# A change to a kernel

A Trainium2 kernel in raw Bass. Each change is traced through the code before it is run; then its result is given, and at the end why.

## The inputs

From the reference program:

~~~python
D_MODEL = 1024
BATCH = 1
SEQ = 512
DEPTH = 1
DEC_BATCH = 8
DEC_SEQ = 8
PAST_LEN = 2048
PAGE_SIZE = 128
A_HEADS = 4
A_KDIM = 128
A_VDIM = 128
A_WIDTH = A_HEADS * A_KDIM
A_CHUNK = 64
B_HEADS = 8
B_HEAD_DIM = 64
B_WIDTH = B_HEADS * B_HEAD_DIM
MOBA_BLOCK = 256
MOBA_TOPK = 3
MOBA_QBLOCK = 64
ROT_DIM = B_HEAD_DIM // 4
ROPE_THETA = 500000.0
N_GROUPS = 4
EXPERTS_PER_GROUP = 8
N_EXPERTS = N_GROUPS * EXPERTS_PER_GROUP
EXPERT_TOPK = 2
D_EXPERT = D_MODEL // 2
MOE_ROWS = 128
IN_WIDTH = 4 * A_WIDTH + 3 * B_WIDTH + 2 * D_MODEL
NORM_EPS = 1e-6
kernel_name = 'hybrid_hgrn2_moba_hmoe_step'
F32 = jnp.float32
_drawn_inputs = setup_inputs
def setup_inputs(seed: int = 0) -> dict:
    key = jax.random.key(seed)
    ks = jax.random.split(key, 32)
    n_pages = PAST_LEN // PAGE_SIZE
    n_pool = (DEC_BATCH * n_pages * 5) // 4
    nrm = lambda k, shape, s: jax.random.normal(k, shape, jnp.float32) * s
    return {
        'x_prompt': nrm(ks[0], (BATCH, SEQ, D_MODEL), 1.0),
        'x_sample': nrm(ks[1], (DEC_BATCH, DEC_SEQ, D_MODEL), 1.0),
        'c_prompt': nrm(ks[2], (BATCH, D_MODEL), 1.0),
        'c_sample': nrm(ks[3], (DEC_BATCH, D_MODEL), 1.0),
        'cache_k': nrm(ks[4], (DEPTH, n_pool, B_HEADS, PAGE_SIZE, B_HEAD_DIM), 1.0),
        'cache_v': nrm(ks[5], (DEPTH, n_pool, B_HEADS, PAGE_SIZE, B_HEAD_DIM), 1.0),
        'state_hgrn': nrm(ks[6], (DEPTH, DEC_BATCH, A_HEADS, A_KDIM, A_VDIM), 0.3),
        'page_table': jax.random.permutation(ks[7], n_pool)[:DEC_BATCH * n_pages]
                      .reshape(DEC_BATCH, n_pages).astype(jnp.int32),
        'w_ada': nrm(ks[8], (DEPTH, D_MODEL, 6 * D_MODEL), D_MODEL ** -0.5),
        'b_ada': nrm(ks[9], (DEPTH, 6 * D_MODEL), 0.01),
        'norm_mix': 1.0 + nrm(ks[10], (DEPTH, D_MODEL), 0.02),
        'norm_ffn': 1.0 + nrm(ks[11], (DEPTH, D_MODEL), 0.02),
        'w_in': nrm(ks[12], (DEPTH, D_MODEL, IN_WIDTH), D_MODEL ** -0.5),
        'hgrn_lb_logits': nrm(ks[13], (DEPTH + 1, A_WIDTH), 0.5),
        'hgrn_norm': 1.0 + nrm(ks[14], (DEPTH, A_VDIM), 0.02),
        'w_proj_a': nrm(ks[15], (DEPTH, A_WIDTH, D_MODEL), A_WIDTH ** -0.5),
        'w_proj_b': nrm(ks[16], (DEPTH, B_WIDTH, D_MODEL), B_WIDTH ** -0.5),
        'w_out': nrm(ks[17], (DEPTH, D_MODEL, D_MODEL), D_MODEL ** -0.5),
        'w_group': nrm(ks[18], (DEPTH, D_MODEL, N_GROUPS), D_MODEL ** -0.5),
        'b_group': nrm(ks[19], (DEPTH, N_GROUPS), 0.01),
        'w_expert_router': nrm(ks[20], (DEPTH, N_GROUPS, D_MODEL, EXPERTS_PER_GROUP), D_MODEL ** -0.5),
        'b_expert_router': nrm(ks[21], (DEPTH, N_GROUPS, EXPERTS_PER_GROUP), 0.01),
        'w_gate': nrm(ks[22], (DEPTH, N_EXPERTS, D_MODEL, D_EXPERT), D_MODEL ** -0.5),
        'w_up': nrm(ks[23], (DEPTH, N_EXPERTS, D_MODEL, D_EXPERT), D_MODEL ** -0.5),
        'w_down': nrm(ks[24], (DEPTH, N_EXPERTS, D_EXPERT, D_MODEL), D_EXPERT ** -0.5),
        'norm_final': 1.0 + nrm(ks[25], (D_MODEL,), 0.02),
    }
def setup_inputs(seed=0):
    import zlib
    import numpy as np
    out = dict(_drawn_inputs(seed))
    spreads = {}
    factors = {'b_expert_router': 7.419, 'norm_final': 21.558, 'hgrn_norm': 2.896, 'b_group': 3.455}
    for name, (base, spread) in spreads.items():
        noise = np.random.default_rng([zlib.crc32(name.encode()), seed]).standard_normal(out[name].shape)
        drawn = base * np.exp(spread * noise) if base else spread * noise
        out[name] = __import__('jax').numpy.asarray(drawn.astype(out[name].dtype))
    for name, factor in factors.items():
        out[name] = (out[name] * factor).astype(out[name].dtype)
    return out
~~~

## The kernel

This version passes the check below. Parts that the changes do not touch are left out, as marked.

~~~python
from contextlib import ExitStack
import concourse.bass as bass
from concourse import mybir
F32 = mybir.dt.float32
I32 = mybir.dt.int32
ALU = mybir.AluOpType
ACT = mybir.ActivationFunctionType
AX = mybir.AxisListType.X
P = 128
D = 1024
KD = D // P
SEQ = 512
NSEQ = 8
TS = 8
NSMP = NSEQ * TS
T = SEQ + NSMP
PT_ = SEQ // P
NT = PT_ + 1
NCOND = 1 + NSEQ
AH = 4
BH = 8
DH = 64
BLK = 256
NBLK = 8
# ... lines 25 to 28 left out
NE = NG * EPG
DE = 512
CAP = 96
ROWS = 32
# ... lines 33 to 39 left out
CHUNK = 4096
SAMPLE_PHASES = (("k", 0), ("k", 1), ("v", 0), ("k", 2), ("v", 1), ("k", 3), ("v", 2), ("v", 3))
IN_ORDER = (0, 1, 4, 5, 2, 3, 6)
LEVELS = (64, 32, 16, 8, 4, 2, 1)
NL = len(LEVELS)
# ... lines 45 to 51 stand in the diff
    _at += _n
NCONST = _at
KEPT = CONST["causal"][0]
ATTN = (KEPT, CONST["before"][0])
ROUTE = (ATTN[1], CONST["reset"][0])
def part(t, at, *dims):
    n = 1
    for d in dims:
        n *= d
    v = t[:, at:at + n]
    if len(dims) == 1:
        return v
    names = "abcde"[:len(dims)]
    return v.rearrange("p (" + " ".join(names) + ") -> p " + " ".join(names), **dict(zip(names, dims)))
def bass_hybrid_step(nc, x_prompt, x_sample, c_prompt, c_sample, cache_k, cache_v, state_hgrn, page_table,
# ... lines 67 to 71 left out
    with ExitStack() as ctx:
        def sb(name, cols, dt=F32):
            return ctx.enter_context(nc.sbuf_tensor(name, [P, cols], dt))
        def sem(name):
            return ctx.enter_context(nc.semaphore(name))
        ps = [ctx.enter_context(nc.psum_tensor(f"bank{i}", [P, 512], F32)) for i in range(8)]
        arena = sb("arena", 6 * CHUNK + 4608 + 5120 + 17408)
        ringA = 0
        SC = 4 * CHUNK
        HT = 6 * CHUNK
        XR = HT + 4608
        QF = XR + 5120
        AG = QF + 4608
        BQ = AG + 5120
        ring = [part(arena, ringA + s * CHUNK, CHUNK) for s in range(6)]
# ... lines 87 to 93 left out
        bq, bk, bv = bqkv
# ... lines 95 to 109 left out
        obT = part(arena, QF + 2304, AH, T)
        qT = part(arena, AG, 4, T)
        qT_odd = part(arena, XR + 1024, 4, SEQ)
        kT = part(arena, AG + 2304, 4, T)
# ... lines 114 to 132 stand in the diff
        gate1 = [part(arena, SC + 2304 + 1024 * i, D) for i in range(2)]
        xg = [part(arena, QF + 1024 * i, D) for i in range(2)]
# ... lines 135 to 143 left out
        C = {}
# ... lines 145 to 151 left out
        ident, ones, before = C["ident"], C["ones"], C["before"]
# ... lines 153 to 169 left out
        mx = sb("mx", 40)
        sm = sb("sm", 40)
        amx = part(arena, XR + 4480, 40)
        blk = sb("blk", 64)
# ... lines 174 to 177 left out
        pages = sb("pages", 128, I32)
# ... lines 179 to 186 left out
        def S_(*names):
            return [sem(n) for n in names]
        c_in, xin, lvl_in, wr_in, attn_in = S_(
            "consts_in", "x_in", "levels_in", "router_in", "attention_constants_in")
        fill = [sem(f"slot{s}_filled") for s in range(6)]
        used = [sem(f"slot{s}_used") for s in range(6)]
# ... lines 193 to 200 left out
        loads, where = [], {}
        for what, slot in zip(plan, slots):
# ... lines 203 to 209 left out
        in_mm, in_ev, zeroed = S_("in_proj_done", "in_proj_copied", "tails_zeroed")
# ... lines 211 to 217 left out
            "new_state_ready", "so_turned_copied")
        hs_r, hq_r, oa_r, oat_mm, oat_r = S_("o_squares", "o_std", "oa_ready", "oa_transposed", "oaT_ready")
# ... lines 220 to 233 stand in the diff
            "x2_ready", "x_again")
        h2b_mm, h2b_r, h2_out, lg_mm = S_("h2_turned", "h2_rows_ready", "h2_stored", "logits_and_ranks_done")
        rt_a, rt_b, rk_r, oh_r, tb_mm, tb_r = S_("route_max", "route_exp", "ranks_taken",
# ... lines 237 to 240 left out
        gu_mm = [sem(f"gate_up_done{i}") for i in range(2)]
        dn_mm = [sem(f"down_done{i}") for i in range(2)]
        gu_ev, hid_mm = S_("gate_up_copied", "gate_up_turned")
        g_in2 = [sem(f"gathered{i}") for i in range(2)]
        sc2 = [sem(f"scattered{i}") for i in range(2)]
        s0_in2 = [sem(f"state_in{i}") for i in range(2)]
        sn_out2 = [sem(f"state_out{i}") for i in range(2)]
        kv_out, g2_mm, g2_r = S_("kv_stored", "gate2_done", "gate2_ready")
        so2_mm, nrm = S_("so_turn_done", "norm_scale")
        yin = [sem(f"y_in{t}") for t in range(NT)]
# ... lines 251 to 265 stand in the diff
        fss = ssq
        msum = part(arena, BQ + 3392, NT, NE)
        slot1 = [part(arena, BQ + 3552 + 128 * i, 128) for i in range(2)]
# ... lines 269 to 288 left out
        for c, x in ((4, bq), (5, bk), (2, ai), (3, ag), (6, bv)):
            in_units += [(c, x[0:(P if t < PT_ else NSMP), t, :]) for t in range(NT)]
        in_bank = [u % 4 + (4 if u >= 16 else 0) for u in range(len(in_units))]
        EARLY, PRODUCTS = 19, AH * (NL + 1)
# ... lines 293 to 309 stand in the diff
        def src_x(t):
            return x_prompt[0, t * P:(t + 1) * P, :] if t < PT_ else x_sample.rearrange("n t d -> (n t) d")
# ... lines 312 to 316 left out
        def _(sp):
            sp.dma_start(cst[:, :], consts[:, 0:KEPT]).then_inc(c_in, 16)
            sp.dma_start(crow[0:1, :], c_prompt).then_inc(c_in, 16)
# ... lines 320 to 333 left out
            for what, slot, f, n in loads[2:]:
                if n:
                    sp.wait_ge(used[slot], n)
                if what[0] == "ada":
                    src = weights(w_ada[0][:, what[1] * 512:(what[1] + 1) * 512])
                    sp.dma_start(slot_view(slot, 8, 512), src).then_inc(fill[slot], 16)
                elif what[0] == "in":
                    src = weights(w_in[0][:, what[1] * 512:(what[1] + 1) * 512])
                    sp.dma_start(slot_view(slot, 8, 512), src).then_inc(fill[slot], 16)
                elif what[0] in ("pa", "pb"):
                    src = weights((w_proj_a if what[0] == "pa" else w_proj_b)[0])
                    sp.dma_start(slot_view(slot, 4, D), src).then_inc(fill[slot], 16)
                elif what[0] == "out":
# ... lines 347 to 353 stand in the diff
                    yield s_, w[0, bass.ds(e, 1)].rearrange("o (k p) n -> p (o k) n", p=P)
            for s_ in range(4):
                sp.wait_ge(used[s_], used0[s_])
            sp.wait_ge(bc_r, 4)
            sp.wait_ge(x2_r, NT)
            sp.wait_ge(ssq_r, 2 * NT)
            def job_load(par, e, done):
                for s_, src in job_weights(None, e, par):
                    if done is not None:
                        sp.wait_ge((gu_mm if s_ % 3 < 2 else dn_mm)[par], done * PASSES)
# ... lines 364 to 372 left out
            with sp.Fori(0, EXTRA) as i:
                with sp.If(njobs > i):
                    e0 = sp.value_load(ctl[0:1, bass.ds(i, 1)], min_val=0, max_val=NE - 1)
# ... lines 376 to 383 left out
        def _(g):
# ... lines 385 to 437 left out
            g.dma_start(s_prompt[0, 0].rearrange("h k v -> k h v"), stP).then_inc(kv_out, 16)
            g.wait_ge(oa_r, 1)
            g.memset(qT[64:128, :, 0:SEQ], 0.0).then_inc(zeroed, 1)
            g.drain()
            g.memset(qT_odd[0:64], 0.0).then_inc(zeroed, 1)
            g.drain()
# ... lines 444 to 453 stand in the diff
                for dst, x in ((k_prompt, bk), (v_prompt, bv)):
                    g.dma_start(dst[0, 0, :, t * P:(t + 1) * P, :].rearrange("h t d -> t h d"),
                                x[:, t, :].rearrange("p (h d) -> p h d", d=DH)).then_inc(kv_out, 16)
            for n in range(NSEQ):
                for dst, x in ((k_sample, bk), (v_sample, bv)):
                    g.dma_start(dst[0, n].rearrange("h t d -> t h d"),
                                x[8 * n:8 * n + 8, PT_, :].rearrange("p (h d) -> p h d", d=DH)).then_inc(kv_out, 16)
            g.wait_ge(ot_r, 4)
# ... lines 462 to 523 left out
        def _(act):
# ... lines 525 to 610 left out
            for u in range(2 * NT):
# ... lines 612 to 615 left out
                src = ps[2 + u % 2][:, 0:4 * r].rearrange("p (k t) -> p k t", t=r)
# ... lines 617 to 621 left out
            for u in range(PT_ * BH):
# ... lines 623 to 626 left out
                act.activation(prob[u % 2][:, 0:(i + 1) * P], ps[u % 2][:, 0:(i + 1) * P], ACT.Exp,
                               bias=mx[:, u:u + 1], scale=0.125, accum_out=sm[:, u:u + 1])
                act.drain().then_inc(ex_r, 1)
            for t in range(PT_):
# ... lines 631 to 644 stand in the diff
                    act.activation(snew[p % 2], snew[p % 2], ACT.Exp, bias=sbias[:, 8:9], scale=0.125,
                                   accum_out=ssum[:, 8:9])
# ... lines 647 to 693 stand in the diff
                    act.wait_ge(mg_r, m - 1)
                for k in range(2):
# ... lines 696 to 768 left out
        def _(pe):
# ... lines 770 to 950 left out
            for t in range(PT_):
                if t >= 2:
                    pe.wait_ge(obt_r, t - 1)
                for k in range(4):
# ... lines 955 to 1068 stand in the diff
                if m:
                    pe.wait_ge(g_r, m)
                for k_, c in ((0, 7 + m // 4), (1, 9 + m // 4)):
                    slot, f, _u = where[("in", c)]
                    pe.wait_ge(fill[slot], f)
# ... lines 1074 to 1087 left out
                for k_, (what, x) in enumerate(((("pa",), oaT), (("pb",), obT))):
                    slot, f, _u = where[what]
# ... lines 1090 to 1231 left out
        def _(v):
            TT, TSC, STT, CP = v.tensor_tensor, v.tensor_scalar, v.scalar_tensor_tensor, v.tensor_copy
# ... lines 1234 to 1400 left out
            for s_ in range(NU + 3):
# ... lines 1402 to 1410 left out
                if 1 <= s_ <= NU:
# ... lines 1412 to 1416 left out
                    CP(probT[u % 2][:, 0:n], ps[2 + u % 2][:, 0:n]).then_inc(pt_r, 1)
                if s_ >= 2 and (s_ - 2) % BH == BH - 1:
                    i = (s_ - 2) // BH
# ... lines 1420 to 1455 stand in the diff
                    TT(eq8, eq8, C["tie"].rearrange("p (i j) -> p i j", j=8), ALU.mult)
# ... lines 1457 to 1463 stand in the diff
                    v.drain()
                    TT(bm8[:, 0:8], bm8[:, 0:8], soff[:, 0:8], ALU.add)
# ... lines 1466 to 1522 stand in the diff
                v.wait_ge(pr_mm, m + 1)
                for k in range(2):
# ... lines 1525 to 1765 left out
def shape_constants():
    import numpy as np
    c = np.zeros((P, NCONST), np.float32)
    def put(name, a):
        at, n = CONST[name]
        c[:, at:at + n] = np.asarray(a, np.float32).reshape(P, n)
# ... lines 1772 to 1774 left out
    put("ones", np.ones((P, P)))
    put("causal", np.where(q <= p, 0.0, -BIG))
# ... lines 1777 to 1783 stand in the diff
    pos[:, 0:PT_] = np.arange(P)[:, None] + P * np.arange(PT_)[None, :]
    pos[:, PT_] = 2048 + np.arange(P) % TS
# ... lines 1786 to 1795 left out
    row = np.arange(P)[:, None] + P * np.arange(NT)[None, :]
# ... lines 1797 to 1811 left out
def kernel(**inputs):
# ... lines 1813 to 1819 left out
    for name, a in given:
        arrays[f"in_{name}_dram"] = a
        args.append(nc.dram_tensor(f"in_{name}_dram", a.shape, _mybir.dt.from_np(a.dtype), kind="ExternalInput").ap())
    for i, shape in enumerate(_OUTS):
        args.append(nc.dram_tensor(f"out_{i}_dram", shape, F32, kind="ExternalOutput").ap())
# ... lines 1825 to 1827 left out
~~~

## The check

Each version is built for the chip and then run in the instruction-level simulator with its race detector on. The run must end, and the outputs must be finite and agree with the reference within bounds. A version can fail by a data race, a semaphore race, a deadlock, NaN or inf, wrong values, a read of memory that it has not written, or a refusal by the build. The simulator fills memory that was never written with NaN and refuses most reads of bytes that still belong to an earlier tile. The race detector takes semaphore waits and drains, with what follows from them, as order. Queue order serves between TensorE's matmuls and transposes, except in the row-tile case below; on another engine it does not order a compute instruction's write after an earlier compute instruction's read, whatever the distance. It also counts as data races, when nothing orders them, two engines on one PSUM bank and 32-partition quadrant, reads included; two matmuls from different row tiles of one tiling mode into one bank and quadrant; and two Pool instructions in which different Q7 cores both read or both write the same 16 partitions, the cores being counted from each operand's start partition. A wait on an engine's compute instruction covers its earlier compute instructions. Most reads of SBUF or PSUM bytes last written under another tensor's name are refused, padding included.

## Change 1, to the kernel above

~~~diff
--- before.py
+++ after.py
@@ -45,7 +45,7 @@
 CONST = {}
 _at = 0
 for _name, _n in (("ident", 128), ("ones", 128), ("seqmask", 8), ("cos", NT * 8), ("sin", NT * 8),
-                  ("causal", 128), ("newmask", 112), ("fold", 64), ("tie", 64),
+                  ("causal", 128), ("newmask", 112), ("select", 128), ("tie", 64),
                   ("before", 128), ("iota", NP), ("slots", 128), ("quarter", 1), ("iotaE", NE), ("ranks8", 8), ("valid", NT), ("payload", NT),
                   ("reset", T), ("levels", 8 * 128)):
     CONST[_name] = (_at, _n)
@@ -114,19 +114,14 @@
         prob = [part(arena, SC + 512 * i, 512) for i in range(2)]
         probT = [part(arena, SC + 1024 + 512 * i, 512) for i in range(2)]
         ob = part(arena, SC + 2048, NT, 512)
-        qbd = part(arena, XR, NSEQ, BH, 16)
-        keyT = [part(arena, XR + 1024 + 1024 * i, BH, 128) for i in range(2)]
-        stS = [part(arena, XR + 3072 + 256 * i, 256) for i in range(2)]
-        newT = part(arena, XR + 3584, 128)
-        pnewT = part(arena, XR + 3712, 128)
-        odiag = [part(arena, XR + 1024 + 128 * i, 128) for i in range(4)]
-        orow = [part(arena, XR + 1536 + 128 * i, 128) for i in range(4)]
-        snew = [part(arena, XR + 4096 + 64 * i, 64) for i in range(2)]
-        qdup = part(arena, XR + 1024, BH, 128)
+        qz = part(arena, BQ, NSEQ, BH, 32)
+        keyT = [[part(arena, XR + 1024 + 2048 * n + 512 * hp, 512) for hp in range(4)] for n in range(2)]
+        snew = [part(arena, SC + 7680 + 64 * i, 64) for i in range(2)]
+        pnewT = part(arena, SC + 7936, 128)
         gseq = [part(arena, SC + 4352, KD, NSMP), part(arena, BQ + 720, KD, NSMP)]
-        S = [part(arena, SC + a, NBLK, 256) for a in (4608, 2048)]
-        accS = [part(arena, SC + a, 4, P) for a in (6656, 7168, 7680, 4096)]
-        probsT = part(arena, SC, NBLK, 2 * BH, 2, TS)
+        S = [part(arena, SC + a, 4, 4, P) for a in (4608, 2048)]
+        accS = part(arena, SC + 6656, 4, 4, DH)
+        PT = part(arena, SC, 4, 2 * BH, 4, TS)
         merged = part(arena, BQ, KD, T)
         sig = [part(arena, SC + 576 * i, T) for i in range(4)]
         res = part(arena, AG, NT, D)
@@ -220,14 +215,11 @@
         rope_r, qkt_mm, qkt_r = S_("rope_ready", "qk_transposed", "qkT_ready")
         sc_mm, mx_r, ex_r, pt_mm, pt_r, pv_mm, ob_r = S_("scores_done", "max_ready", "probs_ready", "probs_transposed",
                                                        "probsT_ready", "pv_done", "ob_rows")
-        qb_mm, key_mm, keyA, keyD, sq_ev, ss_mm, ss_ev = S_(
-            "qdup_done", "keys_transposed", "keysT_a", "keysT_b", "sscores_copied",
-            "sscores_turned", "S_ready")
-        nw_mm, nw_ev, nt_mm, sb_r, sp_r, sT_mm, sT_r, nT_mm, nT_r = S_(
-            "new_scores", "new_copied", "new_turned", "sbias_ready", "sprobs_ready", "sprobs_turned", "sprobsT_ready",
+        key_mm, keyA, keyD, ss_ev = S_("keys_transposed", "keysT_a", "keysT_b", "sscores_copied")
+        nw_mm, sb_r, sp_r, pn_r, sT_mm, sTA, sTD, nT_mm, nT_r = S_(
+            "new_scores", "sbias_ready", "sprobs_ready", "sprobs_normed", "sprobs_turned", "sprobsT_a", "sprobsT_b",
             "newprobs_turned", "newprobsT_ready")
-        spv, od_r, of_mm, or_r, ot_mm, ot_r = S_("spv_done", "odiag_ready", "ofold_done", "orow_ready",
-                                               "orow_turned", "ob_sample_ready")
+        spv, accA, accD, of_mm, ot_r = S_("spv_done", "outputs_copied_a", "outputs_copied_b", "ofold_done", "ob_sample_ready")
         obt_mm, obt_r = S_("ob_transposed", "obT_ready")
         g_mm, g_r, pr_mm, mg_r, bc_mm, bc_r, y_mm, x2_r, xin2 = S_(
             "gates_done", "gates_ready", "branch_done", "merged_ready", "gatebc_done", "gatebc_ready", "y_done",
@@ -251,15 +243,18 @@
         fin_w, fin_a, fin_s, fin_v = S_("second_choice_weighed", "final_sums", "final_std", "final_rows")
         epsv = sm[:, 0:1]
         rows_out = sem("final_rows_stored")
-        acc_r, acc_t, sn_t = S_("outputs_copied", "outputs_turned", "snew_ready")
+        sn_t = sem("snew_ready")
         h_a, mod_r = S_("hT_prompt_ready", "modulation_and_f_ready")
         ada_cp, ada_t = S_("mod_rows_copied", "mod_turned")
-        qdup_r, gseq_r, y_r = S_("qdup_and_qblock_ready", "gates_spread", "y_taken")
+        qdup_r, gseq_r, y_r = S_("sample_queries_spread", "gates_spread", "y_taken")
         qks = sem("sample_scores_done")
-        sbias, ssum, soff, bs8, bm8, rank8 = (blk[:, a:a + 9] for a in (0, 9, 18, 27, 36, 45))
+        sbias, ssum, soff, bm8, rank8 = (blk[:, a:a + 9] for a in (0, 9, 18, 36, 45))
+        bs16 = [mx[:, 16 * i:16 * i + 16] for i in range(2)]
+        bs8 = mx[:, 32:40]
         nm1, m1_ = (blk[:, a:a + 1] for a in (54, 55))
-        rs1 = [blk[:, a:a + 1] for a in (56, 57, 58, 59)]
-        gt8, eq8 = (part(arena, XR + 4352 + a, 8, 8) for a in (0, 64))
+        rs1 = blk[:, 56:57]
+        bmr = sm[:, 8:40]
+        gt8, eq8 = (part(arena, SC + 7808 + a, 8, 8) for a in (0, 64))
         ybuf = [part(arena, 2 * D * t, 2 * D) for t in range(NT)]
         fgain = part(arena, 2 * D * NT, D)
         fsq = part(arena, 2 * D * NT + D, D)
@@ -293,17 +288,17 @@
         in_after = [[] for _ in range(PRODUCTS)]
         for u in range(EARLY, len(in_units)):
             in_after[(u - EARLY) * PRODUCTS // (len(in_units) - EARLY)].append(u)
-        shared = {what for what in where if what[:2] in (("k", 2), ("k", 3), ("v", 3)) and what[2] < 2}
-        def load_pages(eng, what, pgs):
+        def load_pages(eng, what):
             kind, p, c = what
             slot, cache = where[what][0], cache_k if kind == "k" else cache_v
-            dst = ring[slot].rearrange("p (b h c) -> p b h c", b=4, h=BH)
-            for at in range(4):
-                for pg in pgs:
-                    j = (2 * p + at // 2) * 16 + (2 * c + at % 2) * 2 + pg
-                    page = eng.value_load(pages[0:1, j:j + 1], min_val=0, max_val=cache.shape[1] - 1)
-                    src = cache[0, bass.ds(page, 1)].rearrange("o h (i r) d -> i (o h) (r d)", r=2)
-                    eng.dma_start(dst[64 * pg:64 * pg + 64, at], src).then_inc(fill[slot], 16)
+            dst = ring[slot].rearrange("p (n h c) -> p n h c", n=2, h=BH)
+            for n in range(2):
+                j = (2 * p + n) * 16 + 4 * c
+                _ins, pgs = nc.values_load_multi_w_load_instructions(
+                    pages[0:1, j:j + 4], engines=[mybir.EngineType.SP], min_val=0, max_val=cache.shape[1] - 1)
+                for q in (0, 2, 1, 3):
+                    src = cache[0, bass.ds(pgs[q], 1)].rearrange("o h (i r) d -> i (o h) (r d)", r=4)
+                    eng.dma_start(dst[32 * q:32 * q + 32, n], src).then_inc(fill[slot], 16)
         block = ctx.enter_context(nc.Block())
         def rows(t):
             return P if t < PT_ else NSMP
@@ -347,7 +342,7 @@
                     src = weights(w_out[0][:, what[1] * 512:(what[1] + 1) * 512])
                     sp.dma_start(slot_view(slot, 8, 512), src).then_inc(fill[slot], 16)
                 else:
-                    load_pages(sp, what, (0,) if what in shared else (0, 1))
+                    load_pages(sp, what)
             def job_weights(j, e, par):
                 for c, w in enumerate((w_gate, w_up, w_down)):
                     s_ = 3 * par + c
@@ -444,10 +439,6 @@
             g.dma_start(arena[:, AG + 4608:AG + 4608 + ATTN[1] - ATTN[0]], consts[:, ATTN[0]:ATTN[1]]).then_inc(attn_in, 16)
             g.memset(arena[:, XR:XR + 1024], 0.0).then_inc(zeroed, 1)
             g.wait_ge(ob_r, PT_)
-            for par in range(2):
-                g.wait_ge(sn_out2[par], 32)
-            for x in accS:
-                g.memset(x, 0.0).then_inc(zeroed, 1)
             g.wait_ge(in_ev, 41)
             g.wait_ge(rope_r, 2)
             for t in range(PT_):
@@ -631,14 +622,30 @@
                 act.wait_ge(obt_mm, t + 1)
                 act.activation(obT[:, :, t * P:(t + 1) * P], ps[4 + t % 2][:, :].rearrange("p (k t) -> p k t", t=P),
                                ACT.Copy).then_inc(obt_r, 1)
-            def take_scores(p, b):
-                act.wait_ge(ss_mm, p * NBLK + b + 1)
-                act.activation(S[p % 2][:, b, :], ps[6 + b % 2][:, 0:256], ACT.Copy).then_inc(ss_ev, 1)
+            for par in range(2):
+                act.wait_ge(sn_out2[par], 32)
+            def take_keys(s_, n):
+                for hp in range(2):
+                    act.wait_ge(key_mm, 7 * s_ + 4 * n + (0, 2)[hp] + 1)
+                    if s_:
+                        act.wait_ge(qks, s_)
+                    act.activation(keyT[n][hp], ps[hp][:, :], ACT.Copy).then_inc(keyA, 1)
+            def block_of(p, b):
+                return S[p % 2][:, b // 2, :, 64 * (b % 2):64 * (b % 2) + 64]
+            def take_scores(p, c):
+                act.wait_ge(qks, 4 * p + c + 1)
+                for k in range(2):
+                    for a in range(2):
+                        at = 8 * a + 2 * c + k
+                        act.activation(S[p % 2][:, c, a::2, 64 * k:64 * k + 64],
+                                       ps[4 + 2 * a + c % 2][:, 0:256].rearrange("p (r b x) -> p b r x", r=2, b=2)[:, k], ACT.Copy,
+                                       accum_out=bs16[p % 2][:, at:at + 1])
+                    act.drain().then_inc(ss_ev, 1)
             def exps(p, b0, b1):
                 if b0 == 0:
                     act.wait_ge(sb_r, p + 1)
                 for b in range(b0, b1):
-                    act.activation(S[p % 2][:, b, :], S[p % 2][:, b, :], ACT.Exp, bias=sbias[:, b:b + 1], scale=0.125,
+                    act.activation(block_of(p, b), block_of(p, b), ACT.Exp, bias=sbias[:, b:b + 1], scale=0.125,
                                    accum_out=ssum[:, b:b + 1])
                     act.drain()
                 if b1 == NBLK:
@@ -647,47 +654,32 @@
                     act.drain().then_inc(sp_r, 1)
             for kind, p in SAMPLE_PHASES:
                 if kind == "k":
-                    for b in range(NBLK):
-                        for n in range(2):
-                            w = (p * NBLK + b) * 2 + n
-                            act.wait_ge(key_mm, w + 1)
-                            if w >= 2:
-                                act.wait_ge(qks, w - 1)
-                            act.activation(keyT[w % 2][:, 0:4, :],
-                                           ps[2 * (w % 2)][:, :].rearrange("p (h k) -> p h k", k=P), ACT.Copy).then_inc(keyA, 1)
-                        if b:
-                            take_scores(p, b - 1)
-                        q = p * NBLK + b
-                        act.wait_ge(qks, 2 * q + 2)
-                        if q >= 2:
-                            act.wait_ge(ss_mm, q - 1)
-                        act.activation(stS[b % 2], ps[4 + b % 2][:, 0:256], ACT.Copy).then_inc(sq_ev, 1)
-                        if p and b >= 4:
-                            exps(p - 1, 2 * b - 8, 2 * b - 6)
-                    take_scores(p, NBLK - 1)
-                    act.wait_ge(nw_mm, p + 1)
-                    for r in range(2):
-                        x4, y4 = (x[0:64, 0:128].rearrange("p (m r c) -> p m r c", r=2, c=TS)[:, :, r, :]
-                                  for x in (newT, ps[4 + r]))
-                        ins = act.activation(x4, y4, ACT.Copy)
-                    ins.then_inc(nw_ev, 1)
+                    if p >= 2:
+                        act.wait_ge(spv, p - 1)
+                    for c in range(4):
+                        take_keys(4 * p + c, 0)
+                        if c:
+                            take_scores(p, c - 1)
+                        take_keys(4 * p + c, 1)
+                        if p and c >= 2:
+                            exps(p - 1, 4 * c - 8, 4 * c - 4)
+                    take_scores(p, 3)
                 else:
-                    for q in range(4):
-                        act.wait_ge(sT_mm, 4 * p + q + 1)
-                        for r in range(2):
-                            ins = act.activation(
-                                probsT[:, 2 * q:2 * q + 2, :, r, :],
-                                ps[q][:, :].rearrange("p (a r e t) -> p a r e t", a=2, r=2, t=TS)[:, :, r], ACT.Copy)
-                        ins.then_inc(sT_r, 1)
                     act.wait_ge(nT_mm, p + 1)
-                    act.activation(pnewT[0:64, :], ps[4][0:64, 256:384], ACT.Copy).then_inc(nT_r, 1)
+                    if p:
+                        act.wait_ge(spv, p)
+                    act.activation(pnewT[0:64, :], ps[5][0:64, 0:P], ACT.Copy).then_inc(nT_r, 1)
+                    for c in (0, 2):
+                        act.wait_ge(sT_mm, 4 * p + c + 1)
+                        act.activation(PT[:, c].rearrange("p e r t -> p r e t"), ps[c][:, :].rearrange("p (r e t) -> p r e t", r=4, t=TS),
+                                       ACT.Copy).then_inc(sTA, 1)
                     if p == 2:
                         exps(3, 0, NBLK)
-                    for m in [m for m, (what, *_) in enumerate(loads) if what[:2] == ("v", p)]:
-                        what, slot, _f, n = loads[m + 4]
-                        if what in shared:
-                            act.wait_ge(used[slot], n)
-                            load_pages(act, what, (1,))
+                    act.wait_ge(spv, p + 1)
+                    if p:
+                        act.wait_ge(of_mm, p)
+                    act.activation(accS[:, 0:2], ps[6][:, :].rearrange("p (e r d) -> p e r d", e=2, r=4), ACT.Copy)\
+                        .then_inc(accA, 1)
             for m in range(KD):
                 act.wait_ge(g_mm, m + 1)
                 if m >= 2:
@@ -955,114 +947,112 @@
                     ins = TR(ps[4 + t % 2][:, k * P:(k + 1) * P], ob[:, t, k * P:(k + 1) * P], ident)
                 ins.then_inc(obt_mm, 1)
             pe.wait_ge(qdup_r, 1)
-            for h in range(BH):
-                ins = TR(ps[6][:, h * 64:(h + 1) * 64],
-                         qdup[0:NSMP, h, :], ident[0:NSMP, 0:NSMP])
-            ins.then_inc(qb_mm, 1)
-            pe.wait_ge(qdup_r, 2)
             pe.wait_ge(obt_r, PT_)
-            def turn_scores(p, b):
-                q = p * NBLK + b
-                pe.wait_ge(sq_ev, q + 1)
-                if q >= 2:
-                    pe.wait_ge(ss_ev, q - 1)
-                if b == 0 and p >= 2:
-                    pe.wait_ge(acc_r, p - 1)
-                for r in range(2):
-                    ins = TR(ps[6 + b % 2][:, r * P:(r + 1) * P], stS[b % 2][:, r * P:(r + 1) * P], ident)
-                ins.then_inc(ss_mm, 1)
-            def score(w):
-                p, n, b = w // (2 * NBLK), w % 2, w // 2 % NBLK
-                pe.wait_ge(keyA, w + 1)
-                pe.wait_ge(keyD, w + 1)
-                if b >= 2 or p:
-                    pe.wait_ge(sq_ev, p * NBLK + b - 1)
-                if b == 1 and p:
+            folds = []
+            def fold_outputs(bank):
+                p = len(folds)
+                folds.append(p)
+                pe.wait_ge(accA, p + 1)
+                pe.wait_ge(accD, p + 1)
+                sel = C["select"].rearrange("p (r a c) -> p r a c", r=4, a=2)
+                for e in range(4):
+                    for r in range(4):
+                        for par in range(2):
+                            ins = MM(bank[64 * par:64 * par + 64, 16 * e:16 * e + 16], accS[:, e, r, :], sel[:, r, par, :],
+                                     start=(e == 0 and r == 0), stop=(e == 3 and r == 3), skip_group_check=True)
+                ins.then_inc(of_mm, 1)
+            def turn_keys(p, c):
+                s_ = 4 * p + c
+                slot, f, _u = where[("k", p, c)]
+                pe.wait_ge(fill[slot], f)
+                keys = ring[slot].rearrange("p (n h c) -> p n h c", n=2, h=BH)
+                for n in range(2):
+                    for hp in (0, 2, 1, 3):
+                        if s_ or n:
+                            pe.wait_ge((keyA, keyD)[hp // 2], 4 * s_ + 2 * n + hp % 2 - 1)
+                        for o in range(2):
+                            for r in range(2):
+                                ins = TR(ps[hp][:, (2 * o + r) * P:(2 * o + r + 1) * P],
+                                         keys[:, n, 2 * hp + o, P * r:P * r + P], ident)
+                        if n == 0 or hp < 3:
+                            ins.then_inc(key_mm, 1)
+                ins.then_inc(used[slot], 1)
+            def score(p, c):
+                s_ = 4 * p + c
+                pe.wait_ge(keyA, 4 * s_ + 4)
+                pe.wait_ge(keyD, 4 * s_ + 4)
+                if s_ >= 2:
+                    pe.wait_ge(ss_ev, 2 * (s_ - 1))
+                if c == 0 and p:
                     pe.wait_ge(sn_t, p)
-                st = ps[4 + b % 2][:, 0:256].rearrange("p (r n h t) -> p n h r t", r=2, n=2, h=BH)[:, n]
-                for h in range(BH):
-                    ins = MM(st[:, h:BH], keyT[w % 2][:, h, :],
-                             qbd[:, 2 * p + n, h:BH, :].rearrange("p h (r t) -> p h r t", r=2), start=True, stop=True)
+                if c == 1 and folds:
+                    pe.wait_ge(ot_r, len(folds))
+                if c == 0 and p >= 2:
+                    pe.wait_ge(accA, p - 1)
+                if c == 1 and p >= 2:
+                    pe.wait_ge(accD, p - 1)
+                for h4 in range(4):
+                    for a in range(2):
+                        for n in range(2):
+                            for hh in range(2):
+                                h, r0, rr = 4 * hh + h4, 32 * (2 * n + hh), slice(64 * a, 64 * a + 64)
+                                ins = MM(ps[4 + 2 * a + c % 2][r0:r0 + 32, 0:256], qz[rr, 2 * p + n, h, :],
+                                         keyT[n][h // 2][rr, 256 * (h % 2):256 * (h % 2) + 256],
+                                         start=(h4 == 0), stop=(h4 == 3), skip_group_check=True)
                 ins.then_inc(qks, 1)
             def key_phase(p):
-                for b in range(NBLK):
+                for c in range(4):
+                    turn_keys(p, c)
+                    if c == 0 and p >= 2:
+                        pe.wait_ge(ss_ev, 8 * p)
+                        fold_outputs(ps[5])
+                    score(p, c)
+                pe.wait_ge(ss_ev, 2 * (4 * p + 3))
+                for h4 in range(4):
                     for n in range(2):
-                        w = (p * NBLK + b) * 2 + n
-                        slot, f, _u = where[("k", p, b // 2)]
-                        pe.wait_ge(fill[slot], f)
-                        if w >= 2:
-                            pe.wait_ge(keyA, w - 1)
-                            pe.wait_ge(keyD, w - 1)
-                        blk_ = ring[slot].rearrange("p (b h c) -> p b h c", b=4, h=BH)
+                        for hh in range(2):
+                            h, r0 = 4 * hh + h4, 32 * (2 * n + hh)
+                            rr = slice(64 * (h % 2), 64 * (h % 2) + 64)
+                            ins = MM(ps[4 + 2 * (h % 2)][r0:r0 + 32, 0:NSMP], qz[rr, 2 * p + n, h, :], kT[rr, h // 2, SEQ:T],
+                                     start=(h4 < 2), stop=(h4 > 1), skip_group_check=True)
+                ins.then_inc(nw_mm, 1)
+            def value_phase(p):
+                pe.wait_ge(pn_r, p + 1)
+                pe.wait_ge(ss_ev, min(p + 2, 4) * NBLK)
+                TR(ps[5][0:64, 0:P], snew[p % 2], ident).then_inc(nT_mm, 1)
+                for c in range(4):
+                    for r in range(4):
+                        ins = TR(ps[c][:, r * P:(r + 1) * P], S[p % 2][:, c, r, :], ident)
+                    ins.then_inc(sT_mm, 1)
+                if p == 3:
+                    fold_outputs(ps[4])
+                if p:
+                    pe.wait_ge(accA, p)
+                    pe.wait_ge(accD, p)
+                for c in range(4):
+                    pe.wait_ge((sTA, sTD)[c % 2], 2 * p + c // 2 + 1)
+                    slot, f, _u = where[("v", p, c)]
+                    pe.wait_ge(fill[slot], f)
+                    vals = ring[slot].rearrange("p (n h c) -> p n h c", n=2, h=BH)
+                    for n in range(2):
                         for h in range(BH):
-                            ins = TR(ps[2 * (w % 2) + h // 4][:, (h % 4) * P:(h % 4 + 1) * P], blk_[:, 2 * n + b % 2, h, :], ident)
-                        ins.then_inc(key_mm, 1)
-                        if b % 2 and n:
-                            pe.wait_ge(key_mm, w + 1)
-                            pe.sem_inc(used[slot], 1)
-                        if w > p * 2 * NBLK:
-                            score(w - 1)
-                        if n == 1 and b:
-                            turn_scores(p, b - 1)
-                score((p * NBLK + NBLK - 1) * 2 + 1)
-                turn_scores(p, NBLK - 1)
-                pe.wait_ge(sq_ev, (p + 1) * NBLK)
-                nw = [ps[4 + r][0:64, 0:128].rearrange("p (n c) -> p n c", n=2) for r in range(2)]
-                for h in range(BH):
-                    q0 = 64 * (h % 2)
-                    ins = MM(nw[h % 2][:, :, h * 8:h * 8 + 8], kT[q0:q0 + 64, h // 2, SEQ:T],
-                             qT[q0:q0 + 64, h // 2, SEQ + 16 * p:SEQ + 16 * p + 16], start=True, stop=True)
-                ins.then_inc(nw_mm, 1)
-                pe.wait_ge(nw_ev, p + 1)
-                TR(ps[5][:, 0:64], newT[0:64, :], ident[0:64, 0:64]).then_inc(nt_mm, 1)
-            def out_place(n, h):
-                e = n * BH + h
-                return 32 * (e % 4), P * (e // 4)
-            def value_phase(p):
-                pe.wait_ge(sp_r, p + 1)
-                for q in range(4):
-                    for k in range(4):
-                        c = 4 * q + k
-                        ins = TR(ps[q][:, k * P:(k + 1) * P], S[p % 2][:, c // 2, (c % 2) * P:(c % 2 + 1) * P], ident)
-                    ins.then_inc(sT_mm, 1)
-                TR(ps[4][0:64, 256:384], snew[p % 2], ident).then_inc(nT_mm, 1)
-                pe.wait_ge(ss_ev, min(p + 2, 4) * NBLK)
-                if p:
-                    pe.wait_ge(acc_r, p)
-                for b in range(NBLK):
-                    pe.wait_ge(sT_r, 4 * p + b // 2 + 1)
-                    for n in range(2):
-                        slot, f, _u = where[("v", p, b // 2)]
-                        pe.wait_ge(fill[slot], f)
-                        vals = ring[slot].rearrange("p (b h c) -> p b h c", b=4, h=BH)
-                        for h in range(BH):
-                            r0, c0 = out_place(n, h)
-                            ins = MM(ps[6][r0:r0 + 16, c0:c0 + P], probsT[:, b, n * BH + h].rearrange("p r t -> p (r t)"),
-                                     vals[:, 2 * n + b % 2, h, :], start=(b == 0 and n == 0 and h < 4), stop=False,
-                                     skip_group_check=True)
-                        if b % 2 and n:
-                            ins.then_inc(used[slot], 1)
+                            r0, e = 32 * (h % 4), 2 * n + h // 4
+                            ins = MM(ps[6 + n][r0:r0 + 32, 256 * (e % 2):256 * (e % 2) + 256],
+                                     PT[:, c, n * BH + h].rearrange("p r t -> p (r t)"), vals[:, n, h, :], start=(c == 0 and h < 4), stop=False, skip_group_check=True)
+                    ins.then_inc(used[slot], 1)
                 pe.wait_ge(nT_r, p + 1)
                 for n in range(2):
                     for h in range(BH):
-                        r0, c0 = out_place(n, h)
-                        ins = MM(ps[6][r0:r0 + 8, c0:c0 + DH], pnewT[0:64, n * 64 + h * 8:n * 64 + h * 8 + 8],
-                                 bv[0:NSMP, PT_, h * DH:(h + 1) * DH], start=False, stop=(n == 1 and h == BH - 1),
+                        r0, e = 32 * (h % 4), 2 * n + h // 4
+                        e0 = n * 64 + h * TS
+                        ins = MM(ps[6 + n][r0:r0 + TS, 256 * (e % 2):256 * (e % 2) + DH], pnewT[0:64, e0:e0 + TS],
+                                 bv[0:NSMP, PT_, h * DH:(h + 1) * DH], start=False, stop=(h == BH - 1),
                                  skip_group_check=True)
                 ins.then_inc(spv, 1)
             for kind, p in SAMPLE_PHASES:
                 (key_phase if kind == "k" else value_phase)(p)
-            for p in range(4):
-                pe.wait_ge(acc_r, p + 1)
-                for k in range(4):
-                    ins = TR(ps[p][:, k * P:(k + 1) * P], accS[p][:, k, :], ident)
-                ins.then_inc(acc_t, 1)
-            for p in range(4):
-                pe.wait_ge(od_r, p + 1)
-                MM(ps[4 + p][:, 0:DH], odiag[p], C["fold"], start=True, stop=True).then_inc(of_mm, 1)
-            for p in range(4):
-                pe.wait_ge(or_r, p + 1)
-                TR(ps[p][:, 0:P], orow[p], ident).then_inc(ot_mm, 1)
+            pe.wait_ge(ot_r, 3)
+            fold_outputs(ps[4])
             pe.wait_ge(ot_r, 4)
             pe.wait_ge(kv_out, 16 * (2 * (PT_ + NSEQ) + 1))
             for m in range(KD):
@@ -1420,36 +1410,42 @@
                     v.wait_ge(pv_mm, BH * (i + 1))
                     v.reciprocal(amx[:, 32:40], sm[:, BH * i:BH * (i + 1)])
                     v.drain()
+                    if i == 0:
+                        v.wait_ge(kv_out, 16)
                     TT(ob[:, i, :].rearrange("p (h c) -> p h c", c=DH), ps[4 + i % 2][:, :].rearrange("p (h c) -> p h c", c=DH),
                        amx[:, 32:40].unsqueeze(2).to_broadcast([P, BH, DH]), ALU.mult).then_inc(ob_r, 1)
                     v.drain()
-            v.wait_ge(rope_r, 2)
-            q3 = bq[0:NSMP, PT_, :].rearrange("p (h d) -> p h d", d=DH)
-            for k in range(2):
-                CP(qdup[0:NSMP, :, k * DH:(k + 1) * DH], q3)
+            v.wait_ge(qkt_r, 2 * NT)
+            v.wait_ge(zeroed, 3)
+            v.memset(arena[:, BQ:BQ + 2048], 0.0)
+            v.drain()
+            for half in range(2):
+                for h in range(BH):
+                    src, dst = slice(64 * (h % 2), 64 * (h % 2) + 64), slice(64 * half, 64 * half + 64)
+                    CP(qz[dst, :, h, 8 * (h % 4):8 * (h % 4) + TS], qT[src, h // 2, SEQ:T].rearrange("p (n t) -> p n t", t=TS))
             v.drain().then_inc(qdup_r, 1)
-            v.wait_ge(qb_mm, 1)
-            v.wait_ge(zeroed, 3)
-            src = ps[6][:, :].rearrange("p (h n t) -> p n h t", h=BH, t=TS)
-            CP(qbd[0:64, :, :, 0:8], src[0:64])
-            CP(qbd[64:128, :, :, 8:16], src[64:128])
-            v.drain().then_inc(qdup_r, 1)
+            def take_new(p):
+                v.wait_ge(nw_mm, p + 1)
+                if p >= 2:
+                    v.wait_ge(nT_mm, p - 1)
+                m0 = 8 * (6 - 2 * p)
+                TT(snew[p % 2], ps[4][:, 0:64], C["newmask"][:, m0:m0 + 64], ALU.add)
+                v.drain()
+                TT(snew[p % 2], snew[p % 2], ps[6][:, 0:64], ALU.add)
+                v.drain().then_inc(sn_t, 1)
             def choose_blocks(p, step):
-                Sp, sn = S[p % 2], snew[p % 2]
+                sn, bs = snew[p % 2], bs8
                 if step == 0:
-                    v.wait_ge(nt_mm, p + 1)
-                    m0 = 8 * (6 - 2 * p)
-                    TT(sn, ps[5][:, 0:64], C["newmask"][:, m0:m0 + 64], ALU.add)
-                    v.drain().then_inc(sn_t, 1)
                     v.wait_ge(ss_ev, NBLK * (p + 1))
-                    RED(bs8[:, 0:8], Sp, AX, ALU.add)
+                    RED(nm1, sn, AX, ALU.max)
+                    TT(bs8, bs16[p % 2][:, 0:8], bs16[p % 2][:, 8:16], ALU.add)
+                    RED(bmr, S[p % 2].rearrange("p c r (b x) -> p (c r b) x", b=2), AX, ALU.max)
+                    v.drain()
+                    RED(bm8[:, 0:8].rearrange("p (c b) -> p c b", b=2), bmr.rearrange("p (c r b) -> p c b r", r=4, b=2), AX, ALU.max)
                     v.drain()
                 if step == 1:
-                    RED(bm8[:, 0:8], Sp, AX, ALU.max)
-                    RED(nm1, sn, AX, ALU.max)
-                    v.drain()
-                    bj = bs8[:, 0:8].unsqueeze(1).to_broadcast([P, 8, 8])
-                    bi = bs8[:, 0:8].unsqueeze(2).to_broadcast([P, 8, 8])
+                    bj = bs.unsqueeze(1).to_broadcast([P, 8, 8])
+                    bi = bs.unsqueeze(2).to_broadcast([P, 8, 8])
                     TT(gt8, bj, bi, ALU.is_gt)
                     TT(eq8, bj, bi, ALU.is_equal)
                     v.drain()
@@ -1457,7 +1453,6 @@
                     v.drain()
                     TT(gt8, gt8, eq8, ALU.add)
                     v.drain()
-                if step == 2:
                     RED(rank8[:, 0:8], gt8, AX, ALU.add)
                     v.drain()
                     TSC(soff[:, 0:8], rank8[:, 0:8], float(TOPK), -BIG, ALU.is_ge, ALU.mult)
@@ -1466,57 +1461,64 @@
                     v.drain()
                     RED(m1_, bm8[:, 0:8], AX, ALU.max)
                     v.drain()
-                if step == 3:
                     TT(m1_, m1_, nm1, ALU.max)
                     v.drain()
                     TSC(sbias[:, 8:9], m1_, -0.125, None, ALU.mult)
                     v.drain()
                     TSC(sbias[:, 0:8], soff[:, 0:8], sbias[:, 8:9], None, ALU.add).then_inc(sb_r, 1)
-            v.wait_ge(zeroed, 7)
+            def norm_probs(p):
+                v.wait_ge(sp_r, p + 1)
+                RED(rs1, ssum, AX, ALU.add)
+                v.drain()
+                v.reciprocal(rs1, rs1)
+                v.drain()
+                TSC(snew[p % 2], snew[p % 2], rs1, None, ALU.mult)
+                whole = S[p % 2].rearrange("p c r x -> p (c r x)")
+                TSC(whole, whole, rs1, None, ALU.mult)
+                v.drain().then_inc(pn_r, 1)
+            def take_folded(p, bank):
+                v.wait_ge(of_mm, p + 1)
+                CP(obT[:, :, SEQ + 16 * p:SEQ + 16 * p + 16].rearrange("p k (n t) -> p n k t", t=TS),
+                   bank[:, 0:64].rearrange("p (n k t) -> p n k t", n=2, t=TS))
+                v.drain().then_inc(ot_r, 1)
             for kind, p in SAMPLE_PHASES:
                 if kind == "k":
-                    for b in range(NBLK):
+                    for c in range(4):
+                        s_ = 4 * p + c
                         for n in range(2):
-                            w = (p * NBLK + b) * 2 + n
-                            v.wait_ge(key_mm, w + 1)
-                            if w >= 2:
-                                v.wait_ge(qks, w - 1)
-                            CP(keyT[w % 2][:, 4:8, :], ps[2 * (w % 2) + 1][:, :].rearrange("p (h k) -> p h k", k=P))\
-                                .then_inc(keyD, 1)
-                        if p and b < 4:
-                            choose_blocks(p - 1, b)
+                            for hp in (2, 3):
+                                if n and hp == 3:
+                                    slot, _f, u = where[("k", p, c)]
+                                    v.wait_ge(used[slot], u + 1)
+                                else:
+                                    v.wait_ge(key_mm, 7 * s_ + 4 * n + hp % 2 * 2 + 2)
+                                if s_:
+                                    v.wait_ge(qks, s_)
+                                CP(keyT[n][hp], ps[hp][:, :]).then_inc(keyD, 1)
+                        if c == 0 and p >= 2:
+                            take_folded(p - 2, ps[5])
+                        if p and c < 2:
+                            choose_blocks(p - 1, c)
+                    take_new(p)
+                    if p:
+                        norm_probs(p - 1)
                 else:
-                    v.wait_ge(sp_r, p + 1)
-                    RED(rs1[p], ssum, AX, ALU.add)
-                    v.drain()
-                    v.reciprocal(rs1[p], rs1[p])
+                    for c in (1, 3):
+                        v.wait_ge(sT_mm, 4 * p + c + 1)
+                        if p:
+                            v.wait_ge(spv, p)
+                        CP(PT[:, c].rearrange("p e r t -> p r e t"), ps[c][:, :].rearrange("p (r e t) -> p r e t", r=4, t=TS)).then_inc(sTD, 1)
                     if p == 2:
-                        for step in range(4):
+                        for step in range(2):
                             choose_blocks(3, step)
+                        norm_probs(3)
+                    if p == 3:
+                        take_folded(2, ps[4])
                     v.wait_ge(spv, p + 1)
-                    for r0 in (0, 32, 64, 96):
-                        CP(accS[p][r0:r0 + 16], ps[6][r0:r0 + 16, :].rearrange("p (k c) -> p k c", c=P))
-                    v.drain().then_inc(acc_r, 1)
-            for p in range(4):
-                v.wait_ge(acc_t, p + 1)
-                a3 = ps[p][:, :].rearrange("p (e c) -> p e c", c=32)
-                o3 = odiag[p].rearrange("p (e t) -> p e t", t=TS)
-                CP(o3[0:64], a3[0:64, :, 0:TS])
-                CP(o3[64:128], a3[64:128, :, TS:2 * TS])
-                v.drain().then_inc(od_r, 1)
-            for p in range(4):
-                v.wait_ge(of_mm, p + 1)
-                for k in range(2):
-                    TSC(orow[p][:, k * DH:(k + 1) * DH], ps[4 + p][:, 0:DH], rs1[p], None, ALU.mult)
-                v.drain().then_inc(or_r, 1)
-            for p in range(4):
-                v.wait_ge(ot_mm, p + 1)
-                for par in range(2):
-                    s4 = ps[p][64 * par:64 * par + 64, 0:P]\
-                        .rearrange("p (n k r t) -> p k n r t", n=2, r=2, t=TS)[:, :, :, par, :]
-                    d4 = obT[64 * par:64 * par + 64, :, SEQ + 16 * p:SEQ + 16 * p + 16].rearrange("p k (n t) -> p k n t", t=TS)
-                    CP(d4, s4)
-                v.drain().then_inc(ot_r, 1)
+                    if p:
+                        v.wait_ge(of_mm, p)
+                    CP(accS[:, 2:4], ps[7][:, :].rearrange("p (e r d) -> p e r d", e=2, r=4)).then_inc(accD, 1)
+            take_folded(3, ps[4])
             v.wait_ge(kv_out, 16 * (2 * (PT_ + NSEQ) + 1))
             for m in range(KD):
                 v.wait_ge(g_r, m + 1)
@@ -1777,7 +1779,9 @@
     m, s = np.arange(14)[None, :, None], np.arange(8)[None, None, :]
     n2, t = (np.arange(P) // 64)[:, None, None], (np.arange(P) % 8)[:, None, None]
     put("newmask", np.where((m == n2 + 6) & (s <= t), 0.0, -BIG))
-    put("fold", (p % 64) == np.arange(64)[None, :])
+    row = np.arange(P)[:, None, None, None, None]
+    r4, par, c2, t8 = (np.arange(n).reshape([-1 if i == k else 1 for i in range(5)]) for k, n in ((1, 4), (2, 2), (3, 2), (4, 8)))
+    put("select", (row // 8 % 4 == r4) & (row // 32 % 2 == par) & (row // 64 == c2) & (row % 8 == t8))
     half = 8
     inv = np.power(np.float32(500000.0), -(np.arange(half, dtype=np.float32) * np.float32(2.0) / np.float32(16)))
     pos = np.zeros((P, NT), np.float32)
~~~

### Trace

**Step 1. Hunks in order.**
- CONST: "fold" (64) becomes "select" (128); later offsets move by 64.
- Buffers: `qz` at BQ, eight `keyT` at XR+1024, `snew`/`pnewT`/`gt8`/`eq8` in SC, new shapes for `S`, `accS`, `PT`.
- Semaphores: several dropped; `pn_r`, `sTA`/`sTD`, `accA`/`accD` added. `bs16`/`bs8` go into `mx`, `bmr` into `sm`.
- `load_pages`: four pages per sequence, 32 partitions each, SP only.
- Pool: `accS` memsets and `sn_out2` waits removed.
- ACT, PE, DVE: sample attention rewritten over banks 0 to 7.
- Constants: `put("select", ...)`.

**Step 2. Space.** ATTN spans 128+112+128+64 = 432, so AG+4608+432 = AG+5040, below BQ = AG+5120. `keyT` ends at XR+1024+2048+2048 = XR+5120, the end of XR. In SC: PT 0–2048, S[1] 2048–4096, S[0] 4608–6656, accS 6656–7680, snew to 7808, gt8/eq8 to 7936, pnewT to 8064, under 8192. No live pair overlaps.

**Step 3. Does `qz` or `keyT` trample live bytes?** The DVE memset of BQ..BQ+2048 waits `qkt_r` 2*NT, so the q transposes have ended. The stores read `bk`, `bv`. `keyT[0]` covers `qT_odd`, which TensorE read earlier; `key_mm` covers those reads. `keyT[1][2]` covers `amx`, used by DVE with `v.drain()` after the last read. Unprinted users of XR+4520 on cannot be checked. `zeroed` 3 is met by the three memsets left (qT, qT_odd, XR); the wait for 7 went with its memsets.

**Step 4. Page load.** (i r) with r=4 gives 32 partitions by 8 heads by 256, matching `dst[32 * q:32 * q + 32, n]`. Eight DMAs of 16 make 128 per chunk, as before. Block 2c+k is pages 2k and 2k+1, that is x in 64k..64k+63, which `block_of` uses. The four values land in SP registers; their allocation is not printed.

**Step 5. Key handshake.** One chunk gives `key_mm` 4+3 = 7. Order is hp 0,2,1,3: ACT waits 1, 3, 5, 7; DVE waits 2, 4, 6, and `used[slot]` u+1 for the eighth. The chunk makes one `used` increment, on its last transpose. The third field of `where` is built in left-out lines; as the count of earlier uses, u+1 is right. Bank reuse in `turn_keys` waits 4s+2n+hp%2-1: for s=0, n=1, hp=0 that is 1, the first copy; for s=15, n=0, hp=3 it is 60, the last copy of s=14. Rewriting `keyT` waits `qks` s. Each reuse count names the prior key copy or score.

**Step 6. Do score matmuls of two row tiles share a bank?** a=0 uses partitions 0–63 and banks 4/5; a=1 uses 64–127 and banks 6/7. Column quadrant is 2n+hh. `start=(h4 == 0)` clears that quadrant; the next three add, with `qz` zero outside columns 8*(h%4). Both halves of `qz` hold the query. The new scores go even heads to bank 4, odd to bank 6, starts at h4 0 and 1. No bank is shared between row tiles.

**Step 7. Score drain.** `take_scores` makes two `ss_ev` per chunk, eight per pair. Chunk s waits 2*(s-1), covering the take of s-2 from that parity. New scores wait 2*(4p+3), the take of c=2; c=0 of the next pair waits `sn_t`. ACT reads banks 5, 7 for c=3 while DVE reads 4, 6. Output `a::2` matches key row 2r+a. `bs16` columns 8a+2c+k sum to block 2c+k. `mx[:, 0:32]` was last read by prompt exponentials, each followed by `act.drain()`.

**Step 8. Is `S`, `ssum` or `sbias` overwritten early?** ACT waits `spv` p-1 before refilling S for p>=2. `choose_blocks(p)` follows `norm_probs(p-1)`, which waits `sp_r`, so `sbias` is free and `ssum` read. `exps(p-1)` at c=2,3 covers 0–4 and 4–8 after `sb_r`, which DVE raises at c=1 without needing later ACT work. `take_new` waits `nT_mm` p-1 for p>=2. The first SC writes on DVE follow `nw_mm`, which follows `ss_ev`, which follows ACT's `sn_out2` waits. That replaces the Pool waits.

**Step 9. Value phase.** `pn_r` p+1 follows `take_new(p+1)` for p=0,1,2, freeing bank 6; for p=3 it comes in v2. `ss_ev` min(p+2,4)*8 frees 5 and 7. Banks 0–3 were released by `keyA`/`keyD` 4s+4, or by `sTA`/`sTD` from v2 to v3. Output 32 rows (r t) by 256 columns (r' d): bank 6+n, quadrant h%4, column half h//4. `start=(c == 0 and h < 4)` clears each bank and quadrant; heads 4–7 find bits clear and overwrite, as the Trainium skill's page "PSUM — Partial Sum Buffer" states. The new part adds 8 rows by 64 columns, r=r'=0. All 32 rows of every quadrant are written before `accS` copies them. The new-part matmul has K=64 into the bank of K=128 matmuls: one row tile at row 0, another tiling size, not two row tiles of one mode.

**Step 10. Fold.** For head h, e=2n+h//4 and c2=(h%4)//2, column 16e+8c2+t = 32n+8(h//2)+t, partition 64*(h%2)+d. `take_folded` reads (n k t). Diagonal r is chosen by row//8%4. `put` reshapes 4*2*2*8 = 128 columns.

**Step 11. Fold order.** Folds: k2→0, k3→1, v3→2, end→3; DVE takes them at the same places. Bank 5 at k2: `ss_ev` 16 and `accA` 1, which follows ACT's copy out of ps[5]. Then c=1 waits `ot_r` 1 before rewriting bank 5; k3 waits 2. ps[4] in v3 follows `pn_r` 4; the last fold waits `ot_r` 3. Rewriting accS waits `of_mm` p: 1 at v1, 2 at v2, 3 at v3 (raised before `spv` 4). For v3 DVE copies PT, takes fold 2, then waits `spv` 4: no cycle.

**Step 12. Operands.** Each DVE op has at most one PSUM input; Pool touches none. The `bmr` reduction groups (c r b) with strides 512, 128, 64, which merge. `snew` in two TTs is separated by a drain. The added `kv_out` 16 wait can be met only by the state store, since later stores sit behind `ob_r` PT_; no cycle. Row tiles of 64 by 32 columns start at legal 0/64 and 0/32/64/96.

**Step 13. Forecast.** No fault was found. Riskiest is the reuse of banks 4 to 7 among scores, new scores, folds and outputs, closed by `pe.wait_ge(ot_r, len(folds))`, `pe.wait_ge(sn_t, p)` and the `accA`/`accD` waits. What remains is unseen: the third field of `where`, register use of the four-value load, other users of XR's end. The version is expected to pass.

Verdict before the run: it passes the check (chance of passing: 78 in 100).

### Result

The version passed the check. It also gave the right result on a Trainium2 chip.

## Why change 1 passed

A near version failed with a data race:

~~~text
PsumBankConflict: PSUM bank conflict (core 0): PE WRITE(bank4) and the earlier PE WRITE(bank4) both use PSUM bank 4, partitions 0-31, and nothing orders them: the earlier instruction is PE instruction #1078 and engine PE is only synchronized with PE instructions through #1077. PSUM collision: two Tensor Engine matmuls from different row tiles (stationary operands at SBUF partitions 0 and 64, tiling mode 64x32) write the same PSUM bank quadrant (partitions 0-31 and 0-31) without ordering. The PE array runs different row tiles of one tiling mode concurrently; on trn2 this is NRT error 1004 (PSUM_COLLISION) at 4 or more fp32 columns per matmul and silently wrong sums at 1-2 columns.
[cut]
~~~

From that version to this one (the hunks that bear on the fault; 4 others are left out):

~~~diff
--- before.py
+++ after.py
@@ -635,8 +636,10 @@
                 act.wait_ge(qks, 4 * p + c + 1)
                 for k in range(2):
-                    b = 2 * c + k
-                    act.activation(block_of(p, b), ps[4 + c % 2][:, :].rearrange("p (r b x) -> p b r x", r=4, b=2)[:, k], ACT.Copy,
-                                   accum_out=bs8[p % 2][:, b:b + 1]).then_inc(ss_ev, 1)
-                    act.drain()
+                    for a in range(2):
+                        at = 8 * a + 2 * c + k
+                        act.activation(S[p % 2][:, c, a::2, 64 * k:64 * k + 64],
+                                       ps[4 + 2 * a + c % 2][:, 0:256].rearrange("p (r b x) -> p b r x", r=2, b=2)[:, k], ACT.Copy,
+                                       accum_out=bs16[p % 2][:, at:at + 1])
+                    act.drain().then_inc(ss_ev, 1)
             def exps(p, b0, b1):
                 if b0 == 0:
@@ -985,5 +988,8 @@
                 if c == 1 and folds:
                     pe.wait_ge(ot_r, len(folds))
-                out = ps[4 + c % 2][:, :].rearrange("p (r a x) -> p a r x", r=2, a=2)
+                if c == 0 and p >= 2:
+                    pe.wait_ge(accA, p - 1)
+                if c == 1 and p >= 2:
+                    pe.wait_ge(accD, p - 1)
                 for h4 in range(4):
                     for a in range(2):
@@ -991,7 +997,7 @@
                             for hh in range(2):
                                 h, r0, rr = 4 * hh + h4, 32 * (2 * n + hh), slice(64 * a, 64 * a + 64)
-                                ins = MM(out[r0:r0 + 32, a], qz[rr, 2 * p + n, h, :],
+                                ins = MM(ps[4 + 2 * a + c % 2][r0:r0 + 32, 0:256], qz[rr, 2 * p + n, h, :],
                                          keyT[n][h // 2][rr, 256 * (h % 2):256 * (h % 2) + 256],
-                                         start=(h4 == 0 and a == 0), stop=(h4 == 3 and a == 1), skip_group_check=True)
+                                         start=(h4 == 0), stop=(h4 == 3), skip_group_check=True)
                 ins.then_inc(qks, 1)
             def key_phase(p):
@@ -1008,6 +1014,6 @@
                             h, r0 = 4 * hh + h4, 32 * (2 * n + hh)
                             rr = slice(64 * (h % 2), 64 * (h % 2) + 64)
-                            ins = MM(ps[4][r0:r0 + 32, 0:NSMP], qz[rr, 2 * p + n, h, :], kT[rr, h // 2, SEQ:T],
-                                     start=(h4 == 0), stop=(h4 == 3), skip_group_check=True)
+                            ins = MM(ps[4 + 2 * (h % 2)][r0:r0 + 32, 0:NSMP], qz[rr, 2 * p + n, h, :], kT[rr, h // 2, SEQ:T],
+                                     start=(h4 < 2), stop=(h4 > 1), skip_group_check=True)
                 ins.then_inc(nw_mm, 1)
             def value_phase(p):
@@ -1421,12 +1427,17 @@
             def take_new(p):
                 v.wait_ge(nw_mm, p + 1)
+                if p >= 2:
+                    v.wait_ge(nT_mm, p - 1)
                 m0 = 8 * (6 - 2 * p)
                 TT(snew[p % 2], ps[4][:, 0:64], C["newmask"][:, m0:m0 + 64], ALU.add)
+                v.drain()
+                TT(snew[p % 2], snew[p % 2], ps[6][:, 0:64], ALU.add)
                 v.drain().then_inc(sn_t, 1)
             def choose_blocks(p, step):
-                sn, bs = snew[p % 2], bs8[p % 2]
+                sn, bs = snew[p % 2], bs8
                 if step == 0:
                     v.wait_ge(ss_ev, NBLK * (p + 1))
                     RED(nm1, sn, AX, ALU.max)
+                    TT(bs8, bs16[p % 2][:, 0:8], bs16[p % 2][:, 8:16], ALU.add)
                     RED(bmr, S[p % 2].rearrange("p c r (b x) -> p (c r b) x", b=2), AX, ALU.max)
                     v.drain()
~~~

The easiest place to break it was `score`. Partitions 0-63 and 64-127 of `keyT` are contracted separately, with `qz[rr, ...]` stationary at partitions 0 or 64, so each run of four matmuls with `a` 0 is followed by four with `a` 1 in the other row tile of 64x32 mode. The near version sent both to one bank, `out[r0:r0 + 32, a]`, with only the columns split. Its message names this: two PE writes to bank 4, partitions 0-31, stationary operands at partitions 0 and 64, unordered. The pair is likely `h4 == 0`, `n == 0`, `hh == 0` with `a` 0 and 1 in the first chunk; the new scores, all heads in `ps[4]`, carried the same hazard.

The rule comes from the message and the PSUM page: different row tiles of one tiling mode run concurrently and may not write one bank quadrant together without ordering; disjoint columns do not help.

Here `ps[4 + 2 * a + c % 2]` gives partitions 0-63 banks 4/5 and 64-127 banks 6/7, and `ps[4 + 2 * (h % 2)]` splits even and odd heads. `take_scores` loops over `a`, and `take_new` adds `ps[6]`. Banks 6 and 7 also hold value outputs, so `pe.wait_ge(accA, p - 1)` and `pe.wait_ge(accD, p - 1)` guard their reuse.

The trace in hindsight. Step 6 decided it: it asked whether two row tiles share a bank and closed that on the bank index, the exact point where the near version failed. Step 8 is false as worded: "The first SC writes on DVE follow `nw_mm`". The printed `CP(probT...)` and the prompt rows of `ob` are earlier DVE writes into SC; only the sample part's first, `take_new` into SC+7680, follows `nw_mm`. Step 3 (other users of XR+4520 on), step 4 (registers) and step 5 (third field of `where`) rested on left-out lines, as did step 12's claim on `kv_out`. The pass settles for the simulator that the build accepts the loads and that these orders raise no race; the chip result was also right.

To carry over. When a contraction is split over SBUF partitions 0-63 and 64-127, check that the two halves' outputs go to different PSUM banks wherever they hit the same quadrant unordered; separate columns of one bank are not enough.
